# A change to a kernel

A Trainium2 kernel in raw Bass for eight cores. Each change is traced through the code before it is run; then its result is given, and at the end why.

## The inputs

From the reference program:

~~~python
D_MODEL = 1024
BATCH = 1
SEQ = 1024
DEPTH = 1
N_MEM = 256
MLSTM_HEADS = 4
MLSTM_HEAD_DIM = D_MODEL // 8
SB_HEADS = 4
SB_HEAD_DIM = D_MODEL // 16
MEM_HEADS = 4
MEM_HEAD_DIM = D_MODEL // 16
D_MLSTM = MLSTM_HEADS * MLSTM_HEAD_DIM
D_SB = SB_HEADS * SB_HEAD_DIM
D_MEMX = MEM_HEADS * MEM_HEAD_DIM
D_MIX = D_MLSTM + D_SB + D_MEMX
CONV_WIDTH = 4
CHUNK = 128
Q_BLOCK = 128
EPS = 1e-6
SPLIT_SIZES = (D_MLSTM,) * 5 + (MLSTM_HEADS, MLSTM_HEADS) + (D_SB,) * 4 + (D_MEMX,) * 2
D_IN = sum(SPLIT_SIZES)
kernel_name = "hybrid_mlstm_stickbreak_memxattn_layer"
_drawn_inputs = setup_inputs
def setup_inputs(seed: int = 0) -> dict:
    key = jax.random.key(seed)
    ks = jax.random.split(key, 16)
    f32 = jnp.float32
    nrm = lambda k, s: jax.random.normal(k, s, f32)
    return {
        "x": nrm(ks[0], (BATCH, SEQ, D_MODEL)),
        "mem": nrm(ks[1], (BATCH, N_MEM, D_MODEL)),
        "g_pre": 1.0 + 0.05 * nrm(ks[2], (D_MODEL,)),
        "w_in": nrm(ks[3], (D_MODEL, D_IN)) * D_MODEL ** -0.5,
        "conv_w": nrm(ks[4], (CONV_WIDTH, 2 * D_MLSTM)) * CONV_WIDTH ** -0.5,
        "conv_b": 0.01 * nrm(ks[5], (2 * D_MLSTM,)),
        "i_bias": 0.1 * nrm(ks[6], (MLSTM_HEADS,)),
        "f_bias": jnp.linspace(3.0, 6.0, MLSTM_HEADS, dtype=f32) + 0.1 * nrm(ks[7], (MLSTM_HEADS,)),
        "g_mlstm_head": 1.0 + 0.05 * nrm(ks[8], (D_MLSTM,)),
        "g_sb_head": 1.0 + 0.05 * nrm(ks[9], (D_SB,)),
        "g_mem_head": 1.0 + 0.05 * nrm(ks[10], (D_MEMX,)),
        "g_mem": 1.0 + 0.05 * nrm(ks[11], (D_MODEL,)),
        "w_mem_kv": nrm(ks[12], (D_MODEL, 2 * D_MEMX)) * D_MODEL ** -0.5,
        "w_out": nrm(ks[13], (D_MIX, D_MODEL)) * D_MIX ** -0.5,
        "g_post": 1.0 + 0.05 * nrm(ks[14], (D_MODEL,)),
    }
def setup_inputs(seed=0):
    import zlib
    import numpy as np
    out = dict(_drawn_inputs(seed))
    spreads = {}
    factors = {'conv_b': 21.575,
     'i_bias': 200.0,
     'g_mlstm_head': 15.199,
     'g_sb_head': 4.649,
     'g_mem_head': 4.639,
     'g_mem': 3.259}
    for name, (base, spread) in spreads.items():
        noise = np.random.default_rng([zlib.crc32(name.encode()), seed]).standard_normal(out[name].shape)
        drawn = base * np.exp(spread * noise) if base else spread * noise
        out[name] = __import__('jax').numpy.asarray(drawn.astype(out[name].dtype))
    for name, factor in factors.items():
        out[name] = (out[name] * factor).astype(out[name].dtype)
    return out
~~~

## The kernel

This version passes the check below. Parts that the changes do not touch are left out, as marked.

~~~python
from contextlib import ExitStack
import concourse.bass as bass
from concourse import mybir
ALU = mybir.AluOpType
ACT = mybir.ActivationFunctionType
AX_X = mybir.AxisListType.X
F32 = mybir.dt.float32
F32R = mybir.dt.float32r
BF16 = mybir.dt.bfloat16
NCORES = 8
P = 128
S = 1024
D = 1024
KT = D // P
NT = S // P
OWN = NT - 1
PRIOR = S - P
HALF = 512
NM = 256
H = 4
DH = 128
DA = 64
CW = 4
VW = DH + 1
HALO = 4
NQ = P + HALO
EPS = 1e-6
NEG = -1e30
C_QM, C_KM, C_VM, C_OM, C_ZM, C_IF = 0, 512, 1024, 1536, 2048, 2560
C_QS, C_KS, C_VS, C_ZS, C_QC, C_ZC = 2568, 2824, 3080, 3336, 3592, 3848
PT_CW, PT_CB, PT_GPRE, PT_GMEM, PT_GHEAD, N_PT = 0, 32, 40, 48, 56, 64
# ... lines 32 to 40 stand in the diff
             "z_m0": C_ZM, "z_m1": C_ZM + PW}
IN_PANELS = list(PANEL_COL)
# ... lines 43 to 50 stand in the diff
BANK |= {"q_sc": 0, "k_m00": 2, "k_m01": 3, "k_m10": 0, "q_m0": 2, "q_m1": 3, "k_m11": 1}
V_ORDER = [OWN] + list(range(OWN))
BANK |= {f"v_m0_{t}": (n + 2) % 4 for n, t in enumerate(V_ORDER)}
BANK |= {"q_m2": 0, "q_m3": 1, "k_m20": 2, "k_m21": 3, "z_sc": 0, "k_m30": 2, "k_m31": 3}
BANK |= {f"v_m1_{OWN}": 1, "oz0": 0}
BANK |= {f"v_m1_{t}": (1, 2, 3)[t % 3] for t in range(OWN)}
BANK |= {"oz1": 0, "out_b": 3, "out_a": 2}
# ... lines 58 to 64 stand in the diff
PASSES = ((0, 0), (1, 0), (0, 1))
CONV = [("k", 0), ("q", 0), ("q", 1), ("k", 1), ("q", 2), ("q", 3), ("k", 2), ("k", 3)]
ROUNDS = [(0, 1), (2, 3), (4, 5), (6,)]
def hybrid_block(nc, x, x_t, gate_in, mem, mem_t, params, w_in, w_ks, w_vs, w_mem, w_out, g_post, out):
    with ExitStack() as ctx:
        def sem(name):
            return ctx.enter_context(nc.semaphore(name))
        at = {"next": -(-nc.sbuf_base // 64) * 64}
        size = {F32: 4, F32R: 4, BF16: 2}
        def region(nbytes):
            base = at["next"]
            at["next"] = base + -(-nbytes // 64) * 64
            assert at["next"] <= nc.sbuf_top, (at["next"], nc.sbuf_top)
            return {"at": base, "end": at["next"], "base": base}
        def place(reg, name, shape, dt=F32):
            n = size[dt]
            for d in shape[1:]:
                n *= d
            t = nc.alloc_sbuf_tensor_at(name, shape, dt, offset=reg["at"])
            reg["at"] += -(-n // 64) * 64
            assert reg["at"] <= reg["end"], name
            return t
        def again(reg, skip=0):
            return {"at": reg["base"] + skip, "end": reg["end"]}
        PANEL = KT * PW * 4
        r_ht = region(2 * KT * S * 4)
        r_slots = [region(2 * PANEL) for _ in range(3)]
        r_kst, r_t, r_k = region(2 * PANEL), region(2 * KT * VSW * 4), region(H * S * 4)
        r_v = [region(NT * 2 * VW * 4) for _ in range(2)]
        r_bc = region(S * 4)
# ... lines 95 to 111 stand in the diff
            home = home_of(name)
# ... lines 113 to 119 stand in the diff
                n = int(home[1])
                return x_raw[:, :, PW * n:PW * n + PW]
            return w_raw_of[home][:, :, :]
        mt = place(again(r_kst), "mt", [P, 2, KT, NM], F32R)
        m_raw = place(again(r_kst, KT * NM * 4), "m_raw", [P, KT, NM])
        k_stack = place(again(r_kst), "k_stack", [P, H, S], F32R)
        xr_03 = place(again(r_slots[0]), "xr_03", [P, 4, D])
        q = again(r_t)
        sb_room = [place(q, f"sb_room{i}", [P, S]) for i in range(3)]
        k_m = place(again(r_k), "k_m", [P, H, S])
        xr_45 = place(again(r_k), "xr_45", [P, 2, D])
        k_s = place(again(r_k, 2 * S * 4), "k_s", [P, 2, S])
        ks_low = place(again(r_k, 2 * S * 4), "ks_low", [P, 2, S], F32R)
# ... lines 133 to 138 left out
        v_s = place(again(r_v[1]), "v_s", [P, NT, H * DA])
# ... lines 140 to 175 left out
        q_c = place(q, "q_c", [P, 2, P])
# ... lines 177 to 210 left out
        rso = place(r_c, "rso", [P, 1])
        ps = ctx.enter_context(nc.psum_tensor("ps", [P, 8 * HALF], F32))
        def bank(b, n=HALF, off=0, parts=P):
# ... lines 214 to 220 stand in the diff
        ident_ready, consts_ready, warm_ready = sem("ident_ready"), sem("consts_ready"), sem("warm_ready")
        ks_hi, ks_lo, hi_done, lo_done, m_hi, m_lo = (sem(n) for n in (
            "ks_hi", "ks_lo", "hi_done", "lo_done", "m_hi", "m_lo"))
        sq_act, sq_dve, means_ready, factors_ready, bc_done, bc_ready = (sem(n) for n in (
            "sq_act", "sq_dve", "means_ready", "factors_ready", "bc_done", "bc_ready"))
        norms_ready = sem("norms_ready")
        kc_copied, ks_copied, kc_scaled, ks_scaled, ks_high, ks_lowed = (sem(n) for n in (
            "kc_copied", "ks_copied", "kc_scaled", "ks_scaled", "ks_high", "ks_lowed"))
        ks_moved = [sem(f"ks_moved{h}") for h in range(H)]
        qt_ready, qt_done, q_ready, q_low = sem("qt_ready"), sem("qt_done"), sem("q_ready"), sem("q_low")
        w_hi, w_lo, w_lo_pool = sem("w_hi"), sem("w_lo"), sem("w_lo_pool")
        pj_done = sem("pj_done")
        bank_free = [sem(f"bank_free{b}") for b in range(4)]
        fabs_ready, fsoft, lf_ready, sums_done, gm_ready, gmt_done, mrow_ready = (sem(n) for n in (
            "fabs_ready", "fsoft", "lf_ready", "sums_done", "gm_ready", "gmt_done", "mrow_ready"))
        ct_done, cols_log, cols_ready, dm_masked, d_ready = (sem(n) for n in (
            "ct_done", "cols_log", "cols_ready", "dm_masked", "d_ready"))
        mem_scores_done, mx_ready, p_ready = sem("mem_scores_done"), sem("mx_ready"), sem("p_ready")
        p_turned, pct_ready, mem_sums_done = (sem(n) for n in ("p_turned", "pct_ready", "mem_sums_done"))
        z_done, k_ready, b_ready, a_ready, t_done, t_copied, av_done, os_ready = (sem(n) for n in (
            "z_done", "k_ready", "b_ready", "a_ready", "t_done", "t_copied", "av_done", "os_ready"))
        cv_scaled, cv_first, cv_sum, cv_sig, cv_out = (sem(n) for n in (
            "cv_scaled", "cv_first", "cv_sum", "cv_sig", "cv_out"))
        zsc_sig, y_sc = sem("zsc_sig"), sem("y_sc")
        ones_set = sem("ones_set")
        v_ready = [sem(f"v_ready{p}") for p in range(2)]
        kt_done, kw_ready, kv_done = sem("kt_done"), sem("kw_ready"), sem("kv_done")
        st_done, sd_ready, n_done, ns_first, cst_ready, inter_done, ns_done = (sem(n) for n in (
            "st_done", "sd_ready", "n_done", "ns_first", "cst_ready", "inter_done", "ns_done"))
        oz_sig, z_gated, g_done, y_m = (sem(n) for n in ("oz_sig", "z_gated", "g_done", "y_m"))
        yt_done, yt_high, yt_low = sem("yt_done"), sem("yt_high"), sem("yt_low")
        out_squared, res_ready = sem("out_squared"), sem("res_ready")
        self_act, self_dve, self_pool = sem("self_act"), sem("self_dve"), sem("self_pool")
        class Chain:
            def __init__(self, eng, s):
                self.eng, self.s, self.n = eng, s, 0
            def __call__(self, ins):
                ins.then_inc(self.s, 1)
# ... lines 259 to 277 left out
        def _(sp):
# ... lines 279 to 281 left out
            def panel(name, after=()):
                assert name == PANELS[len(fetched)], name
                before = [n for n in fetched if HOME[n] == HOME[name]]
                fetched.append(name)
                if before and before[-1] in LAST_USE:
                    sp.wait_ge(pj_done, G[LAST_USE[before[-1]]] + 1)
                src = (w_mem[("mem_k", "mem_v").index(name)] if name in ("mem_k", "mem_v") else w_vs if name == "v_s"
                       else w_out[int(name[3])] if name[:3] == "out" else w_in[IN_PANELS.index(name)])
                sp.dma_start(w_raw(name), src).then_inc(s_raw[HOME[name]], 16)
            fetched.append("k_s")
            for n, (k, tok) in enumerate(X_PARTS):
                sp.dma_start(x_raw[:, k, tok], x_t[k][:, tok]).then_inc(s_xt[n], 16)
            panel("mem_k")
            sp.dma_start(m_raw[:, :, :], mem_t).then_inc(s_mt, 16)
            panel("mem_v")
            panel("v_s")
            sp.dma_start(xr_45[:, :, :], x3[:, 4:6, :]).then_inc(s_x[0], 16)
            sp.dma_start(xr_67[:, :, :], x3[:, 6:8, :]).then_inc(s_x[1], 16)
            sp.dma_start(mraw[:, :, :], mem3).then_inc(s_mem, 16)
            sp.wait_ge(pj_done, G["k_s11"] + 1)
# ... lines 302 to 311 stand in the diff
                             head_part(ks_low, h)[:, h // 2, :].bitcast(F32)).then_inc(ks_moved[h], 16)
            panel("q_m0")
            panel("v_m0")
# ... lines 315 to 328 stand in the diff
            sp.dma_start(gpost[:, :], bass.AP(g_post.tensor, 0, [[0, P], [1, D]])).then_inc(s_end, 16)
            panel("out2")
            panel("out3")
            sp.wait_ge(pj_done, G["v_m1_1"] + 1)
            panel("out0")
            sp.wait_ge(pj_done, G["v_m1_3"] + 1)
            panel("out1")
            for half in range(2):
                sp.wait_ge(res_ready, half + 1)
                cs = slice(HALF * half, HALF * half + HALF)
                sp.dma_start(out[:, cs], result[:, cs]).then_inc(s_result, 16)
            sp.wait_ge(s_result, 32)
        @block.gpsimd
        def _(pool):
# ... lines 343 to 363 left out
            for name in LOW_POOL:
                pool.wait_ge(w_hi, SPLIT.index(name) + 1)
                raw, hi, lo = w_raw(name), w_part(name, 0), w_part(name, 1)
                for k in range(0, KT, 2):
                    ks = slice(k, k + 2)
                    ins = pool.tensor_tensor(lo[:, ks, :], raw[:, ks, :], hi[:, ks, :].bitcast(F32), ALU.subtract)
                ins.then_inc(w_lo_pool, 1)
        @block.tensor
        def _(pe):
            htp, mtp = (ht[:, 0], ht[:, 1]), (mt[:, 0], mt[:, 1])
            def wait_high(name):
                pe.wait_ge(w_hi, SPLIT.index(name) + 1)
            def wait_low(name):
                if name in LOW_POOL:
                    pe.wait_ge(w_lo_pool, LOW_POOL.index(name) + 1)
                else:
                    pe.wait_ge(w_lo, SPLIT.index(name) + 1)
            def open_group(name):
                before = [n for n in GROUPS[:G[name]] if BANK[n] == BANK[name]]
# ... lines 383 to 395 stand in the diff
                if first == 0:
# ... lines 397 to 418 stand in the diff
            for _ in range(WARM_UP):
                last = pe.matmul(bank(7, P), ident[:, :], ident[:, :], start=True, stop=True)
            last.then_inc(warm_ready, 1)
            def keys_of(half, a, first, end):
                features(f"k_s{half}{a}", "k_s", a, slice(HALF * half, HALF * half + HALF), first, end)
            def keys_low(n):
                pe.wait_ge(ks_lo, n + 1)
                for half in range(2):
# ... lines 427 to 434 stand in the diff
                        for a in range(2):
                            keys_of(half, a, 2 * k + i, 2 * k + i + 1)
# ... lines 437 to 439 left out
            for half in range(2):
                for a in range(2):
                    keys_of(half, a, LOW + 4, 3 * KT)
            pe.wait_ge(m_lo, KT)
            for n in range(2):
                features(f"mem_k{n}", "mem_k", n, slice(0, NM), src=mtp)
            for t in range(2):
                tokens(f"mem_v{t}", ("mem_v",), t, mtp)
# ... lines 448 to 455 left out
            def gate_sums():
                pe.wait_ge(lf_ready, 1)
                pe.wait_ge(consts_ready, 1)
                pe.matmul(bank(7, OWN * H, H), tri[:, 0, :], lf[:, 0:OWN, :], start=True, stop=False,
                          skip_group_check=True)
                pe.matmul(bank(7, OWN * H), ones[:, :], lf_behind[:, :, :], start=False, stop=False,
                          skip_group_check=True)
                pe.matmul(bank(7, H, NT * H), tri[:, 1, :], lf[:, OWN, :], start=False, stop=True,
                          skip_group_check=True).then_inc(sums_done, 1)
# ... lines 465 to 476 left out
            def maxima_turned():
                pe.wait_ge(gm_ready, 1)
                pe.transpose(bank(7, P, 0, H), gm[:, :], ident[:, :])
                pe.transpose(bank(7, P, P, H), la[:, OWN, :], ident[:, :]).then_inc(gmt_done, 1)
# ... lines 481 to 502 left out
            def sb_turn(h, part):
                pe.wait_ge(a_ready, h + 1)
                if h or part:
                    pe.wait_ge(t_copied, 2 * h + part)
# ... lines 507 to 512 left out
            def sb_values(h):
# ... lines 514 to 519 left out
                last.then_inc(av_done, 1)
            def own_queries(m):
                b, panel, a = open_group(f"q_m{m}"), f"q_m{m // 2}", m % 2
                tok = slice(PRIOR - HALO, S)
# ... lines 524 to 531 left out
                last.then_inc(pj_done, 1)
# ... lines 533 to 558 left out
            def own_scores(p):
                for a in (2 * p, 2 * p + 1):
                    pe.wait_ge(cv_out, max(conv_no("k", a), conv_no("q", a)))
                if p == 0:
                    pe.wait_ge(t_copied, 2 * H)
                else:
                    pe.wait_ge(yt_high, 2)
                    pe.wait_ge(yt_low, 2)
                for n, h in enumerate((2 * p, 2 * p + 1)):
                    last = pe.matmul(bank(6, P, P * n), k_m[:, h, PRIOR:S], q_m[:, h, :], start=True, stop=True)
                last.then_inc(st_done, 1)
# ... lines 570 to 595 left out
            def add_state(p, r):
# ... lines 597 to 601 left out
                for j, t in enumerate(ROUNDS[r]):
                    for i in range(2):
                        last = pe.matmul(bank(5, VW, VW * i), kw[:, r % 2, 2 * j + i, :], v_m[p][:, t, i, :],
                                         start=(t == 0 and i == 0), stop=(t == OWN - 1 and i == 1),
                                         skip_group_check=True)
# ... lines 607 to 619 left out
            def turn_m(p):
# ... lines 621 to 624 left out
                else:
                    pe.wait_ge(sd_ready, 2)
                for n in range(2):
# ... lines 628 to 634 stand in the diff
            key_part(0, 0, 1)
            maxima_turned()
            mem_scores()
# ... lines 638 to 663 left out
            def values(p, t):
                for part in range(3):
                    token_part(f"v_m{p}_{t}", f"v_m{p}", t, part)
# ... lines 667 to 694 left out
            own_scores(0)
            turn_keys(0, 3)
            add_state(0, 2)
            key_part(2, 1, 1)
# ... lines 699 to 712 stand in the diff
            turn_keys(1, 0)
            values(1, 3)
            turn_keys(1, 1)
            add_state(1, 0)
            values(1, 4)
            turn_keys(1, 2)
            add_state(1, 1)
# ... lines 720 to 749 stand in the diff
                    for n, (i, j) in enumerate(PASSES):
                        ins = pe.matmul(bank(BANK["out_a"]), y_part(k, i), htp[j][:, k, 0:HALF],
                                        start=(first and k == ks[0] and n == 0),
                                        stop=(last_of_all and k == ks[-1] and n == 2))
                return ins
# ... lines 755 to 757 left out
            open_group("out_a")
            wait_low("out1")
            output_a(early, True, False)
            open_group("out_b")
            wait_low("out3")
# ... lines 763 to 767 left out
            output_b([2, 3], False, True).then_inc(pj_done, 1)
            output_a([2, 3], False, True).then_inc(pj_done, 1)
        @block.scalar
        def _(act):
            chain = Chain(act, self_act)
# ... lines 773 to 781 stand in the diff
                assert name == SPLIT[len(raised)], name
                raised.append(name)
                act.wait_ge(s_raw[HOME[name]], 16 * sum(HOME[n] == HOME[name] and n != "k_s"
                                                        for n in PANELS[:PANELS.index(name) + 1]))
                func(w_part(name, 0), w_raw(name), ACT.Copy).then_inc(w_hi, 1)
            def x_high(n):
                k, tok = X_PARTS[n]
                act.wait_ge(s_xt[n], 16)
                func(ht[:, 0, k, tok], x_raw[:, k, tok], ACT.Copy, scale=pt[:, PT_GPRE + k:PT_GPRE + k + 1]
                     ).then_inc(hi_done, 1)
            def copy_group(name, dst, n, copied, count):
                act.wait_ge(pj_done, G[name] + 1)
                func(dst, bank(BANK[name], n), ACT.Copy).then_inc(copied, 1)
                act.wait_ge(copied, count)
                act.sem_inc(bank_free[BANK[name]], 1)
            def squares(src, t):
                chain(func(ps[:, 4 * HALF:6 * HALF], src, ACT.Square, accum_out=ssx[:, t:t + 1]))
# ... lines 799 to 814 stand in the diff
                func(mt[:, 0, k, :], m_raw[:, k, :], ACT.Copy, scale=pt[:, PT_GMEM + k:PT_GMEM + k + 1]
                     ).then_inc(m_hi, 1)
            for half in range(2):
                for a in range(2):
                    copy_group(f"k_s{half}{a}", k_s[:, a, HALF * half:HALF * half + HALF], HALF, ks_copied,
                               2 * half + a + 1)
            high("mem_v")
            high("v_s")
            act.wait_ge(s_x[0], 16)
            squares(xr_45[:, 0, :], 4)
            for n in range(2):
                copy_group(f"mem_k{n}", k_c[:, n, :], NM, kc_copied, n + 1)
# ... lines 827 to 830 left out
            for n in range(2):
                copy_group(f"mem_v{n}", v_c[:, n, :], NM, kc_copied, n + 3)
            act.wait_ge(s_x[2], 16)
            squares(xr_03[:, 0, :], 0)
            squares(xr_03[:, 2, :], 2)
            act.wait_ge(means_ready, 1)
# ... lines 837 to 844 stand in the diff
            for h in range(H):
                act.wait_ge(ks_scaled, h // 2 + 1)
                func(head_part(k_stack, h)[:, h, :], head_part(k_s, h)[:, h // 2, :], ACT.Copy).then_inc(ks_high, 1)
# ... lines 848 to 851 left out
            own_rs = rsx[:, OWN:OWN + 1]
            act.wait_ge(pj_done, G["q_sc"] + 1)
            b = BANK["q_sc"]
            for i in range(2):
                func(q_twice[:, :, i, :], bank(b, PW).rearrange("p (h e) -> p h e", h=H), ACT.Copy, scale=own_rs)
            func(sq[:, 0:PW], bank(b, PW, PW), ACT.Copy, scale=own_rs).then_inc(qt_ready, 1)
# ... lines 858 to 861 left out
            func(q_c[:, :, :].rearrange("p m t -> p (m t)"), bank(4, PW), ACT.Copy).then_inc(q_ready, 1)
# ... lines 863 to 875 left out
            def conv_first(kind, a):
                src, first, dst, c = conv_tile(kind, a)
# ... lines 878 to 880 left out
            def conv_sigmoid(kind, a):
                src, first, dst, c = conv_tile(kind, a)
                act.wait_ge(cv_sum, conv_no(kind, a))
                func(src[:, first:], dst, ACT.Sigmoid).then_inc(cv_sig, 1)
            z = ps[:, 4 * HALF:6 * HALF]
            def sb_keep(h):
                act.wait_ge(z_done, h + 1)
                if h >= 2:
                    act.wait_ge(av_done, h - 1)
# ... lines 890 to 894 left out
            def copy_values(p, n, t):
                name = f"v_m{p}_{t}"
                act.wait_ge(pj_done, G[name] + 1)
                func(v_m[p][:, t, :, 0:DH], bank(BANK[name], PW).rearrange("p (h e) -> p h e", h=2), ACT.Copy,
                     scale=rsx[:, t:t + 1]).then_inc(v_ready[p], 1)
                act.wait_ge(v_ready[p], n + 1)
                act.sem_inc(bank_free[BANK[name]], 1)
            def turned_shares(part):
                act.wait_ge(p_turned, part + 1)
                func(pc_t[:, HALF * part:HALF * part + HALF], bank(6), ACT.Copy).then_inc(pct_ready, 1)
# ... lines 905 to 933 left out
            copy_values(0, 0, V_ORDER[0])
            conv_sigmoid("q", 0)
            conv_sigmoid("q", 1)
            copy_values(0, 1, V_ORDER[1])
            high("k_m1")
            for n, t in enumerate(V_ORDER[2:4]):
                copy_values(0, n + 2, t)
            conv_sigmoid("k", 1)
# ... lines 942 to 949 stand in the diff
            conv_first("q", 2)
            conv_first("q", 3)
            conv_sigmoid("q", 2)
            conv_sigmoid("q", 3)
            high("o_m0")
            conv_first("k", 2)
            act.wait_ge(pj_done, G["z_sc"] + 1)
            func(gates[:, HALF:D], bank(BANK["z_sc"]), ACT.Sigmoid, scale=own_rs).then_inc(zsc_sig, 1)
            conv_sigmoid("k", 2)
            high("z_m0")
# ... lines 960 to 966 stand in the diff
                act.wait_ge(pj_done, G[f"oz{p}"] + 1)
                if p:
                    act.wait_ge(z_gated, 1)
# ... lines 970 to 976 stand in the diff
            copy_values(1, 3, V_ORDER[3])
            high("out3")
            copy_values(1, 4, V_ORDER[4])
# ... lines 980 to 987 stand in the diff
            turned_high(3, yt_m[1], PW, 2)
            act.wait_ge(pj_done, G["out_b"] + 1)
            func(bank(4), bank(BANK["out_b"]), ACT.Square, accum_out=sso[:, 0:1]).then_inc(out_squared, 1)
            act.wait_ge(pj_done, G["out_a"] + 1)
            func(bank(5), bank(BANK["out_a"]), ACT.Square, accum_out=sso[:, 1:2]).then_inc(out_squared, 1)
# ... lines 993 to 997 left out
        def _(dve):
# ... lines 999 to 1003 left out
            def x_low(n):
                k, tok = X_PARTS[n]
                dve.wait_ge(hi_done, n + 1)
                dve.scalar_tensor_tensor(out=ht[:, 1, k, tok], in0=x_raw[:, k, tok],
                                         scalar=pt[:, PT_GPRE + k:PT_GPRE + k + 1],
                                         in1=ht[:, 0, k, tok].bitcast(F32), op0=ALU.mult, op1=ALU.subtract
                                         ).then_inc(lo_done, 1)
            lowered = []
            def low(name):
                assert name == SPLIT[len(lowered)], name
                lowered.append(name)
                dve.wait_ge(w_hi, SPLIT.index(name) + 1)
                dve.tensor_tensor(w_part(name, 1), w_raw(name), w_part(name, 0).bitcast(F32), ALU.subtract
                                  ).then_inc(w_lo, 1)
            dve.wait_ge(s_par, 16)
            for n, (k, tok) in enumerate(X_PARTS):
# ... lines 1020 to 1026 stand in the diff
            low("mem_k")
            for k in range(KT):
                dve.wait_ge(m_hi, k + 1)
# ... lines 1030 to 1032 left out
            low("mem_v")
# ... lines 1034 to 1036 left out
            low("v_s")
# ... lines 1038 to 1049 left out
            def low_part_of_keys(h):
                dve.wait_ge(ks_high, h + 1)
                dve.tensor_tensor(head_part(ks_low, h)[:, h // 2, :], head_part(k_s, h)[:, h // 2, :],
                                  head_part(k_stack, h)[:, h, :].bitcast(F32), ALU.subtract).then_inc(ks_lowed, 1)
            def values_scaled(t):
                dve.wait_ge(pj_done, G[f"v_s{t}"] + 1)
                b = BANK[f"v_s{t}"]
                dve.tensor_scalar(gt[:, t, :], bank(b, GW, PW), rsx[:, t:t + 1], None, ALU.mult)
                chain(dve.tensor_scalar(v_s[:, t, :], bank(b, PW), rsx[:, t:t + 1], None, ALU.mult))
                dve.sem_inc(bank_free[b], 1)
            for t in range(4):
# ... lines 1061 to 1069 stand in the diff
                dve.tensor_tensor(k_s[:, m, :], k_s[:, m, :], rs_bc[:, :], ALU.mult).then_inc(ks_scaled, 1)
            values_scaled(6)
            low_part_of_keys(0)
            values_scaled(7)
# ... lines 1074 to 1089 left out
            for h in range(H):
                ins = dve.tensor_tensor_scan(lf_behind[:, ::-1, h], ones[:, 0:OWN], lf[:, OWN - 1::-1, h], 0.0,
                                             ALU.mult, ALU.add)
            ins.then_inc(lf_ready, 1)
# ... lines 1094 to 1106 left out
            dve.tensor_tensor(la[:, OWN, :], la[:, OWN, :], bank(7, H, NT * H), ALU.subtract).then_inc(gm_ready, 1)
# ... lines 1108 to 1127 left out
            dve.tensor_copy(cols[:, NT + 1, :], la[:, OWN, :]).then_inc(cols_log, 1)
            dve.tensor_tensor(dm[:, :, :], bank(7).rearrange("p (h t) -> p h t", h=H),
                              maskd[:, :].unsqueeze(1).broadcast_to([P, H, P]), ALU.add).then_inc(dm_masked, 1)
            def conv_scale(kind, a):
                src = conv_tile(kind, a)[0]
                if kind == "q":
                    b = BANK[f"q_m{a}"]
                    dve.wait_ge(pj_done, G[f"q_m{a}"] + 1)
# ... lines 1136 to 1138 left out
                    dve.tensor_tensor(src, src, rs_bc[:, PRIOR - HALO:S], ALU.mult).then_inc(cv_scaled, 1)
                else:
                    b = BANK[f"k_m{a}0"]
                    dve.wait_ge(pj_done, G[f"k_m{a}1"] + 1)
                    dve.tensor_tensor(src, ps[:, b * HALF:b * HALF + S], rs_bc[:, :], ALU.mult).then_inc(cv_scaled, 1)
# ... lines 1144 to 1146 left out
            def conv_taps(kind, a):
                src, first, dst, c = conv_tile(kind, a)
                width = S if kind == "k" else NQ
                dve.wait_ge(cv_first, conv_no(kind, a))
                for j in (2, 1, 0):
# ... lines 1152 to 1154 left out
                    ins = dve.scalar_tensor_tensor(out=o, in0=src[:, max(first - back, 0):width - back], scalar=w,
# ... lines 1156 to 1158 left out
                ins.then_inc(cv_sum, 1)
            def conv_gate(kind, a):
                src, first, dst, c = conv_tile(kind, a)
                dve.wait_ge(cv_sig, conv_no(kind, a))
                dve.scalar_tensor_tensor(out=dst, in0=dst, scalar=DH ** -0.5 if kind == "k" else 1.0,
                                         in1=src[:, first:], op0=ALU.mult, op1=ALU.mult).then_inc(cv_out, 1)
# ... lines 1165 to 1173 left out
            def sb_turned(h, part):
                dve.wait_ge(t_done, 2 * h + part + 1)
                if part == 0:
                    dve.wait_ge(a_ready, h + 1)
                dve.tensor_copy(share_of(h)[:, HALF * part:HALF * part + HALF], bank(6)).then_inc(t_copied, 1)
# ... lines 1179 to 1208 left out
            dve.wait_ge(av_done, H)
# ... lines 1210 to 1249 left out
            def pair_sums(p):
                hs = slice(2 * p, 2 * p + 2)
                dve.wait_ge(inter_done, p + 1)
                for n in range(2):
                    h = 2 * p + n
                    ins = dve.scalar_tensor_tensor(out=ns[:, h, :], in0=bank(7, VW, VW * n),
                                                   scalar=cols[:, OWN, h:h + 1], in1=ns[:, h, :], op0=ALU.mult,
                                                   op1=ALU.add)
                ins.then_inc(ns_done, 1)
# ... lines 1259 to 1283 left out
            def pair_out(p):
                for n in range(2):
                    h = 2 * p + n
                    ins = dve.scalar_tensor_tensor(out=gates[:, P * h:P * h + P], in0=ns[:, h, 0:DH],
                                                   scalar=cf4[:, h:h + 1], in1=sq[:, P * h:P * h + P], op0=ALU.mult,
                                                   op1=ALU.mult)
                ins.then_inc(y_m, 1)
            def turned_low(n, dst, width, first):
                dve.wait_ge(yt_high, n)
                for m in range(width // P):
                    ins = dve.scalar_tensor_tensor(out=dst[1][:, m, :], in0=bank(6, P, P * m),
                                                   scalar=pt[:, PT_GHEAD + first + m:PT_GHEAD + first + m + 1],
# ... lines 1296 to 1303 stand in the diff
            conv_scale("q", 2)
            conv_scale("q", 3)
            weighted_keys(0, 2)
# ... lines 1307 to 1309 left out
            low("v_m1")
# ... lines 1311 to 1320 left out
            chain(dve.scalar_tensor_tensor(out=gates[:, HALF:D], in0=bank(BANK["z_sc"]), scalar=own_rs,
                                           in1=gates[:, HALF:D], op0=ALU.mult, op1=ALU.mult))
            dve.sem_inc(bank_free[BANK["z_sc"]], 1)
# ... lines 1324 to 1330 left out
                              ).then_inc(y_sc, 1)
            conv_scale("k", 3)
            low("z_m0")
# ... lines 1334 to 1344 stand in the diff
            turned_low(2, yt_m[0], PW, 0)
            weighted_keys(1, 3)
            decayed_scores(1)
# ... lines 1348 to 1353 left out
            turned_low(3, yt_m[1], PW, 2)
# ... lines 1355 to 1366 left out
def kernel(**inputs):
# ... lines 1368 to 1373 left out
    def panels(w, cols, n):
# ... lines 1375 to 1411 left out
~~~

## The check

Each version is built for the chip and then run in the instruction-level simulator with its race detector on. The run must end, and the outputs must be finite and agree with the reference within bounds. A version can fail by a data race, a semaphore race, a deadlock, NaN or inf, wrong values, a read of memory that it has not written, or a refusal by the build. The simulator fills memory that was never written with NaN and refuses most reads of bytes that still belong to an earlier tile.

## Change 1, to the kernel above

~~~diff
--- before.py
+++ after.py
@@ -32,9 +32,9 @@
 PW = 256
 GW = 2 * H
 VSW = PW + GW
-HOME = {"k_s": "S0", "mem_k": "S1", "mem_v": "S2", "v_s": "T", "k_m0": "S1", "q_s": "S2", "q_c": "S0", "q_m0": "S2",
-        "v_m0": "S0", "k_m1": "S1", "q_m1": "S2", "z_c": "K", "z_s": "T", "v_m1": "S0", "o_m0": "S2", "z_m0": "K",
-        "o_m1": "T", "z_m1": "S1", "out2": "S2", "out3": "K", "out0": "H0", "out1": "H1"}
+HOME = {"k_s": "S0", "mem_k": "S1", "mem_v": "S2", "v_s": "T", "k_m0": "S1", "q_c": "S2", "q_s": "S0", "q_m0": "S2",
+        "v_m0": "S0", "k_m1": "S1", "q_m1": "S2", "z_s": "K", "z_c": "T", "v_m1": "S0", "o_m0": "S2", "z_m0": "K",
+        "z_m1": "T", "o_m1": "S1", "out2": "S2", "out3": "K", "out0": "H0", "out1": "H1"}
 PANELS = list(HOME)
 PANEL_COL = {"k_s": C_KS, "q_s": C_QS, "q_c": C_QC, "k_m0": C_KM, "k_m1": C_KM + PW, "q_m0": C_QM, "q_m1": C_QM + PW,
              "z_s": C_ZS, "z_c": C_ZC, "v_m0": C_VM, "v_m1": C_VM + PW, "o_m0": C_OM, "o_m1": C_OM + PW,
@@ -43,8 +43,8 @@
 LAST_USE = {"k_s": "k_s11", "mem_k": "mem_k1", "mem_v": "mem_v1", "v_s": "v_s7", "k_m0": "k_m11", "q_s": "q_sc", "q_c": "q_sc",
             "q_m0": "q_m1", "v_m0": "v_m0_6", "k_m1": "k_m31", "q_m1": "q_m3", "z_s": "z_sc", "z_c": "z_sc",
             "o_m0": "oz0", "z_m0": "oz0"}
-SPLIT = ["mem_k", "mem_v", "v_s", "k_m0", "q_s", "q_c", "q_m0", "v_m0", "k_m1", "q_m1", "z_c", "z_s", "v_m1",
-         "o_m0", "z_m0", "o_m1", "z_m1", "out2", "out3", "out0", "out1"]
+SPLIT = ["mem_k", "mem_v", "v_s", "k_m0", "q_c", "q_s", "q_m0", "v_m0", "k_m1", "q_m1", "z_s", "z_c", "v_m1",
+         "o_m0", "z_m0", "z_m1", "o_m1", "out2", "out3", "out0", "out1"]
 LOW_POOL = ["out2", "out3", "out0", "out1"]
 BANK = {"k_s00": 0, "k_s01": 1, "k_s10": 2, "k_s11": 3, "mem_k0": 0, "mem_k1": 1, "mem_v0": 2, "mem_v1": 3}
 BANK |= {f"v_s{t}": t % 4 for t in range(NT)}
@@ -58,7 +58,8 @@
 GROUPS = list(BANK)
 G = {name: n for n, name in enumerate(GROUPS)}
 X_PARTS = [(0, slice(0, HALF)), (0, slice(HALF, S))] + [(k, slice(0, S)) for k in range(1, KT)]
-WARM_UP = 24
+KS_PARTS = [slice(0, 1), slice(1, 2), slice(2, 4), slice(4, 6), slice(6, 8)]
+WARM_UP = 20
 LOW = 2 * KT
 WEIGHTS_STAY = [(0, i, k) for k in range(KT) for i in range(2)] + [(1, 0, k) for k in range(KT)]
 WEIGHTS_MOVE = [(i, 0, k) for k in range(KT) for i in range(2)] + [(0, 1, k) for k in range(KT)]
@@ -95,17 +96,15 @@
         r_c = {"at": at["next"], "end": nc.sbuf_top}
         ht = place(r_ht, "ht", [P, 2, KT, S], F32R)
         x_raw = place(again(r_ht, KT * S * 4), "x_raw", [P, KT, S])
-        w_hi_of, w_lo_of, w_raw_of = {}, {}, {}
-        def panel_at(home, reg, name, width=PW):
-            n = KT * width * 4
-            w_hi_of[home] = place(again(reg), f"{name}_hi", [P, KT, width], F32R)
-            w_lo_of[home] = place(again(reg, n), f"{name}_lo", [P, KT, width], F32R)
-            w_raw_of[home] = place(again(reg, n), f"{name}_raw", [P, KT, width])
-        for i in range(3):
-            panel_at(f"S{i}", r_slots[i], f"w{i}")
-        panel_at("VS", r_t, "wvs", VSW)
-        panel_at("T", r_t, "wt")
-        panel_at("K", r_kst, "wk")
+        HOMES = ("S0", "S1", "S2", "K", "T")
+        w_regions = (*r_slots, r_kst, r_t)
+        homes = place({"at": r_slots[0]["base"], "end": r_t["end"]}, "w", [P, len(HOMES), 2, KT, PW], F32R)
+        w_raw_of = {home: place(again(reg, PANEL), f"w_raw_{home}", [P, KT, PW]) for home, reg in zip(HOMES, w_regions)}
+        wvs = place(again(r_t), "wvs", [P, 2, KT, VSW], F32R)
+        w_raw_of["VS"] = place(again(r_t, KT * VSW * 4), "wvs_raw", [P, KT, VSW])
+        def two_panels(names, i, k):
+            a, b = (HOMES.index(HOME[n]) for n in names)
+            return homes[:, a:b + 1:b - a, i, k, :]
         def home_of(name):
             return "VS" if name == "v_s" else HOME[name]
         def w_part(name, i):
@@ -113,7 +112,7 @@
             if home[0] == "H":
                 n = int(home[1])
                 return ht[:, i, :, PW * n:PW * n + PW]
-            return (w_hi_of, w_lo_of)[i][home][:, :, :]
+            return wvs[:, i, :, :] if home == "VS" else homes[:, HOMES.index(home), i, :, :]
         def w_raw(name):
             home = home_of(name)
             if home[0] == "H":
@@ -214,7 +213,7 @@
             return ps[0:parts, b * HALF + off:b * HALF + off + n]
         s_par, s_gate, s_end, s_result, s_mt, s_mem = (sem(n) for n in (
             "s_par", "s_gate", "s_end", "s_result", "s_mt", "s_mem"))
-        s_ks = [sem(f"s_ks{i}") for i in range(KT // 2)]
+        s_ks = [sem(f"s_ks{i}") for i in range(len(KS_PARTS))]
         s_xt = [sem(f"s_xt{i}") for i in range(KT + 1)]
         s_x = [sem(f"s_x{i}") for i in range(3)]
         s_raw = {home: sem(f"s_raw_{home}") for home in ("S0", "S1", "S2", "T", "K", "H0", "H1", "H2")}
@@ -302,10 +301,10 @@
             sp.dma_start(xr_03[:, :, :], x3[:, 0:4, :]).then_inc(s_x[2], 16)
             sp.dma_start(gate_par[:, :], gate_in).then_inc(s_gate, 16)
             panel("k_m0")
-            panel("q_s")
+            panel("q_c")
             sp.wait_ge(sq_act, 5)
             sp.wait_ge(sq_dve, 5)
-            panel("q_c")
+            panel("q_s")
             for h in range(H):
                 sp.wait_ge(ks_lowed, h + 1)
                 sp.dma_start(head_part(k_stack, h + 1)[:, h, :].bitcast(F32),
@@ -315,14 +314,14 @@
             panel("k_m1")
             panel("q_m1")
             sp.wait_ge(z_done, H)
+            panel("z_s")
+            sp.wait_ge(av_done, H)
             panel("z_c")
-            sp.wait_ge(av_done, H)
-            panel("z_s")
             panel("v_m1")
             panel("o_m0")
             panel("z_m0")
+            panel("z_m1")
             panel("o_m1")
-            panel("z_m1")
             sp.wait_ge(kv_done, len(ROUNDS))
             sp.wait_ge(n_done, 1)
             sp.dma_start(x_own[:, :], x[PRIOR:S, :]).then_inc(s_end, 16)
@@ -383,13 +382,14 @@
                 if before:
                     pe.wait_ge(*release_of(before[-1]))
                 return BANK[name]
-            def product(dst, stat, move, passes, panel, first=0, end=3 * KT):
+            def product(dst, stat, move, passes, panels, first=0, end=3 * KT):
                 for n in range(first, end):
                     i, j, k = passes[n]
-                    if n == 0 and panel != "k_s":
-                        wait_high(panel)
-                    if n == LOW and panel != "k_s":
-                        wait_low(panel)
+                    for panel in panels:
+                        if n == 0 and panel != "k_s":
+                            wait_high(panel)
+                        if n == LOW and panel != "k_s":
+                            wait_low(panel)
                     last = pe.matmul(dst, stat(i, k), move(j, k), start=(n == 0), stop=(n == 3 * KT - 1))
                 return last
             def features(name, panel, a, tok, first=0, end=3 * KT, src=htp):
@@ -397,22 +397,27 @@
                     open_group(name)
                 last = product(bank(BANK[name], tok.stop - tok.start),
                                lambda i, k: w_part(panel, i)[:, k, P * a:P * a + P],
-                               lambda j, k: src[j][:, k, tok], WEIGHTS_STAY, panel, first, end)
+                               lambda j, k: src[j][:, k, tok], WEIGHTS_STAY, (panel,), first, end)
                 if end == 3 * KT:
                     last.then_inc(pj_done, 1)
                 return last
             def tokens(name, panels, t, src=htp):
                 open_group(name)
-                for a, panel in enumerate(panels):
-                    n = VSW if panel == "v_s" else PW
-                    last = product(bank(BANK[name], n, PW * a), lambda i, k: src[i][:, k, P * t:P * t + P],
-                                   lambda j, k: w_part(panel, j)[:, k, 0:n], WEIGHTS_MOVE, panel)
-                last.then_inc(pj_done, 1)
+                n = VSW if panels == ("v_s",) else PW
+                product(bank(BANK[name], n), lambda i, k: src[i][:, k, P * t:P * t + P],
+                        lambda j, k: w_part(panels[0], j)[:, k, 0:n], WEIGHTS_MOVE, panels).then_inc(pj_done, 1)
+            def own_tokens(name, panels, first=0, end=3 * KT):
+                if first == 0:
+                    open_group(name)
+                last = product(bank(BANK[name]).rearrange("p (a n) -> p a n", a=2), lambda i, k: htp[i][:, k, PRIOR:S],
+                               lambda j, k: two_panels(panels, j, k), WEIGHTS_MOVE, panels, first, end)
+                if end == 3 * KT:
+                    last.then_inc(pj_done, 1)
             def token_part(name, panel, t, part):
                 if part == 0:
                     open_group(name)
                 last = product(bank(BANK[name], PW), lambda i, k: htp[i][:, k, P * t:P * t + P],
-                               lambda j, k: w_part(panel, j)[:, k, :], WEIGHTS_MOVE, panel, KT * part, KT * part + KT)
+                               lambda j, k: w_part(panel, j)[:, k, :], WEIGHTS_MOVE, (panel,), KT * part, KT * part + KT)
                 if part == 2:
                     last.then_inc(pj_done, 1)
             pe.wait_ge(ident_ready, 1)
@@ -427,8 +432,7 @@
                     for a in range(2):
                         keys_of(half, a, LOW + 2 * n, LOW + 2 * n + 2)
             for k in range(KT):
-                if k % 2 == 0:
-                    pe.wait_ge(ks_hi, k // 2 + 1)
+                pe.wait_ge(ks_hi, 1 + max(n for n, ks in enumerate(KS_PARTS) if ks.start <= k))
                 for i, ready in enumerate((hi_done, lo_done)):
                     for half in range(2):
                         pe.wait_ge(ready, k + 2 if k else half + 1)
@@ -628,7 +632,7 @@
                     c = P * (2 * p + n)
                     last = pe.transpose(bank(6, P, P * n), gates[:, c:c + P], ident[:, :])
                 last.then_inc(yt_done, 1)
-            tokens("q_sc", ("q_s", "q_c"), OWN)
+            own_tokens("q_sc", ("q_s", "q_c"))
             key_part(0, 0, 0)
             gate_sums()
             queries_turned()
@@ -699,14 +703,14 @@
             own_values(0)
             add_state(0, 3)
             key_part(2, 1, 2)
-            tokens("z_sc", ("z_s", "z_c"), OWN)
+            own_tokens("z_sc", ("z_s", "z_c"))
             inter(0)
             for half in range(2):
                 for part in range(3):
                     key_part(3, half, part)
             values(1, OWN)
             turn_sc()
-            tokens("oz0", ("o_m0", "z_m0"), OWN)
+            own_tokens("oz0", ("o_m0", "z_m0"))
             values(1, 0)
             values(1, 1)
             values(1, 2)
@@ -720,30 +724,25 @@
             turn_m(0)
             values(1, 5)
             turn_keys(1, 3)
+            own_scores(1)
+            token_part("v_m1_6", "v_m1", 6, 0)
             add_state(1, 2)
-            own_scores(1)
-            values(1, 6)
-            open_group("oz1")
-            tokens_of = lambda a, panel, first, end: product(
-                bank(BANK["oz1"], PW, PW * a), lambda i, k: htp[i][:, k, PRIOR:S],
-                lambda j, k: w_part(panel, j)[:, k, :], WEIGHTS_MOVE, panel, first, end)
-            tokens_of(0, "o_m1", 0, KT)
+            token_part("v_m1_6", "v_m1", 6, 1)
+            token_part("v_m1_6", "v_m1", 6, 2)
+            own_tokens("oz1", ("o_m1", "z_m1"), 0, KT)
             add_state(1, 3)
             own_values(1)
-            tokens_of(0, "o_m1", KT, LOW)
+            own_tokens("oz1", ("o_m1", "z_m1"), KT, LOW)
             inter(1)
-            tokens_of(0, "o_m1", LOW, 3 * KT)
-            tokens_of(1, "z_m1", 0, 3 * KT).then_inc(pj_done, 1)
+            own_tokens("oz1", ("o_m1", "z_m1"), LOW)
             def y_part(k, i):
                 return yt_sc[i][:, k - H, :] if k >= H else yt_m[k // 2][i][:, k % 2, :]
             def output_b(ks, first, last_of_all):
                 for k in ks:
                     for n, (i, j) in enumerate(PASSES):
-                        for a, panel in enumerate(("out2", "out3")):
-                            ins = pe.matmul(bank(BANK["out_b"], PW, PW * a), y_part(k, i), w_part(panel, j)[:, k, :],
-                                            start=(first and k == ks[0] and n == 0 and a == 0),
-                                            stop=(last_of_all and k == ks[-1] and n == 2 and a == 1),
-                                            skip_group_check=True)
+                        ins = pe.matmul(bank(BANK["out_b"]).rearrange("p (a n) -> p a n", a=2), y_part(k, i),
+                                        two_panels(("out2", "out3"), j, k), start=(first and k == ks[0] and n == 0),
+                                        stop=(last_of_all and k == ks[-1] and n == 2))
                 return ins
             def output_a(ks, first, last_of_all):
                 for k in ks:
@@ -773,9 +772,9 @@
             def func(dst, src, f, **kwargs):
                 return act.activation(dst, src, f, **kwargs)
             act.dma_start(pt[:, :], params).then_inc(s_par, 16)
-            for n in range(KT // 2):
-                ks = slice(2 * n, 2 * n + 2)
-                act.dma_start(w_raw("k_s")[:, ks, :], w_ks[n]).then_inc(s_ks[n], 16)
+            for n, ks in enumerate(KS_PARTS):
+                src = w_ks[ks.start // 2][:, ks.start % 2:ks.start % 2 + ks.stop - ks.start, :]
+                act.dma_start(w_raw("k_s")[:, ks, :], src).then_inc(s_ks[n], 16)
             act.preload_act_table_set("natural_log_exp_and_others")
             raised = []
             def high(name):
@@ -799,16 +798,18 @@
                 act.sem_inc(sq_act, 1)
             def keys_high(n):
                 act.wait_ge(s_ks[n], 16)
-                ks = slice(2 * n, 2 * n + 2)
+                ks = KS_PARTS[n]
                 func(w_part("k_s", 0)[:, ks, :], w_raw("k_s")[:, ks, :], ACT.Copy).then_inc(ks_hi, 1)
             keys_high(0)
             act.wait_ge(s_par, 16)
-            for n in range(3):
-                x_high(n)
-            for n in range(1, KT // 2):
+            x_high(0)
+            x_high(1)
+            keys_high(1)
+            x_high(2)
+            for n in range(2, len(KS_PARTS)):
                 keys_high(n)
-                x_high(2 * n + 1)
-                x_high(2 * n + 2)
+                x_high(2 * n - 1)
+                x_high(2 * n)
             high("mem_k")
             act.wait_ge(s_mt, 16)
             for k in range(KT):
@@ -837,8 +838,8 @@
             chain(func(rsx[:, :], rsx[:, :], ACT.Ln))
             func(rsx[:, :], rsx[:, :], ACT.Exp, scale=-0.5).then_inc(factors_ready, 1)
             high("k_m0")
+            high("q_c")
             high("q_s")
-            high("q_c")
             act.wait_ge(bc_done, 1)
             func(rs_bc[:, :], ps[:, 4 * HALF:6 * HALF], ACT.Copy).then_inc(bc_ready, 1)
             func(rm_bc[:, :], bank(6, NM), ACT.Copy).then_inc(bc_ready, 1)
@@ -942,8 +943,8 @@
             high("q_m1")
             for n, t in enumerate(V_ORDER[4:6]):
                 copy_values(0, n + 4, t)
+            high("z_s")
             high("z_c")
-            high("z_s")
             for n, t in enumerate(V_ORDER[6:]):
                 copy_values(0, n + 6, t)
             high("v_m1")
@@ -960,7 +961,7 @@
             norm_factors(1, slice(0, 2 * H + 2))
             act.preload_act_table_set("sigmoid_and_others")
             conv_first("k", 3)
-            high("o_m1")
+            high("z_m1")
             copy_values(1, 0, V_ORDER[0])
             turned_high(1, yt_sc, HALF, H)
             def gate_sigmoid(p):
@@ -970,7 +971,7 @@
                 func(og[:, :], bank(BANK[f"oz{p}"]), ACT.Sigmoid, scale=own_rs).then_inc(oz_sig, 1)
             conv_sigmoid("k", 3)
             gate_sigmoid(0)
-            high("z_m1")
+            high("o_m1")
             copy_values(1, 1, V_ORDER[1])
             high("out2")
             copy_values(1, 2, V_ORDER[2])
@@ -980,8 +981,8 @@
             high("out0")
             copy_values(1, 5, V_ORDER[5])
             turned_high(2, yt_m[0], PW, 0)
+            copy_values(1, 6, V_ORDER[6])
             high("out1")
-            copy_values(1, 6, V_ORDER[6])
             copy_values(1, 7, V_ORDER[7])
             gate_sigmoid(1)
             norm_factors(2, slice(2 * H + 2, 3 * H))
@@ -1020,7 +1021,7 @@
                 x_low(n)
                 if k and k % 2 == 0 or k == KT - 1:
                     m = k // 2 - 1 if k < KT - 1 else k // 2
-                    dve.wait_ge(ks_hi, m + 1)
+                    dve.wait_ge(ks_hi, m + 2)
                     ks = slice(2 * m, 2 * m + 2)
                     dve.tensor_tensor(w_part("k_s", 1)[:, ks, :], w_raw("k_s")[:, ks, :],
                                       w_part("k_s", 0)[:, ks, :].bitcast(F32), ALU.subtract).then_inc(ks_lo, 1)
@@ -1061,9 +1062,9 @@
                 values_scaled(t)
             low("k_m0")
             values_scaled(4)
+            low("q_c")
+            values_scaled(5)
             low("q_s")
-            values_scaled(5)
-            low("q_c")
             dve.wait_ge(bc_ready, 1)
             dve.wait_ge(ks_copied, 4)
             for m in range(2):
@@ -1296,8 +1297,8 @@
                                                    in1=dst[0][:, m, :].bitcast(F32), op0=ALU.mult, op1=ALU.subtract)
                 ins.then_inc(yt_low, 1)
             low("q_m1")
+            low("z_s")
             low("z_c")
-            low("z_s")
             dve.wait_ge(cols_ready, 1)
             weighted_keys(0, 0)
             weighted_keys(0, 1)
@@ -1334,11 +1335,11 @@
             conv_taps("k", 3)
             turned_low(1, yt_sc, HALF, H)
             conv_gate("k", 3)
-            low("o_m1")
+            low("z_m1")
             gate_pair(0)
             pair_factors(0)
             pair_out(0)
-            low("z_m1")
+            low("o_m1")
             weighted_keys(1, 0)
             weighted_keys(1, 1)
             weighted_keys(1, 2)
~~~

### Trace

1. The diff in order.
 - `HOME`/`SPLIT`: q_c to S2, q_s to S0, z_s to K, z_c to T, z_m1 to T, o_m1 to S1.
 - `KS_PARTS` has five pieces; `WARM_UP` is 20.
 - One SBUF tensor `homes` replaces the hi/lo tensors; `two_panels`, `wvs` and a new `w_part` go with it.
 - `s_ks` has five semaphores; the SP order follows the new panels.
 - `product` takes several panels; `own_tokens` writes 512 columns. `ks_hi` waits change.
 - q_sc, z_sc, oz0, oz1 and out_b use paired panels. `own_scores(1)` and v_m1_6 part 0 precede `add_state(1, 2)`.
 - ACT: key split, swapped `high` calls, `copy_values(1, 6, ...)` before `high("out1")`.
 - DVE: `ks_hi` wait is `m + 2`; `low` calls are swapped.

2. Does `homes` lie on its five regions? PANEL = 8·256·4 = 8192 bytes. Three slots and r_kst take 16384 each, and r_t takes 2·8·264·4 = 16896. The regions are allocated consecutively in the order slots, kst, t, which is `HOMES` S0, S1, S2, K, T. The tensor needs 5·16384 = 81920 of 82432 bytes. Home n starts at 16384·n, hi at +0 and lo at +8192; raw is also at +8192, as before. `wvs` has lo at 8·264·4 = 8448, the offset of its raw view. All agree.

3. Does `homes[:, a:b + 1:b - a, i, k, :]` select two panels in the right order? q_s, q_c: 0:3:2 gives 0, 2. z_s, z_c: 3:5:1 gives 3, 4. o_m0, z_m0: 2:4:1 gives 2, 3. o_m1, z_m1: 1:5:3 gives 1, 4. out2, out3 gives 2, 3. Every pair has a < b, so column half 0 is still the first panel. The largest step is 3·4096 = 12288 elements, below the 16-bit field limit. Partitions stay in dim 0, N is 2·256 = 512 and the fp32 output is one 2 KiB bank. The operand is legal by the Trainium skill's matmul and PSUM pages.

4. Accumulation: q_sc formerly had two sequential groups in one bank. Now n = 0 starts all 512 columns and n = 23 stops them. oz1 is split 0..8, 8..16, 16..24, with `add_state(1, 3)` on bank 5 and `inter(1)` on bank 7 between, while oz1 is bank 0. By the skill's PSUM page, `first_mm` clears only its own bank, so partial sums survive. out_b starts only at its first k and first pass, covering both halves. No stale or lost sum.

5. Does each home get overwritten too early?
 - S0: q_s waits k_s11, and its `panel` stands after `sq_act` 5 and `sq_dve` 5, which guard xr_03. v_m0 then waits q_sc.
 - S2: q_c waits mem_v1; q_m0 waits q_sc.
 - K: z_s follows `z_done` H, the last use of k_stack; z_m0 waits z_sc; out3 waits oz0.
 - T: z_c follows `av_done` H, the guard z_s had there; z_m1 waits z_sc.
 - S1: o_m1 waits k_m31.
 Each replacement enters a home at the position and under the wait its predecessor had. The tenants at lines 133 to 138 are unseen, but the S2 fetch position did not move.

6. Orders and asserts: SP issues k_m0, q_c, q_s, q_m0, v_m0, k_m1, q_m1, z_s, z_c, v_m1, o_m0, z_m0, z_m1, o_m1, matching `PANELS`. The changed `high` and `low` calls follow `SPLIT`. `s_raw` counts: q_c in S2 waits 32, q_s in S0 waits 16 because k_s is excluded, z_m1 in T waits 48 (v_s, z_c, z_m1), and o_m1 in S1 waits 64 (mem_k, k_m0, k_m1, o_m1). Every count equals the transfers issued. DRAM sources use `IN_PANELS`, built from the unchanged `PANEL_COL`.

7. Key pieces. Sources: piece 0 takes w_ks[0] 0:1, piece 1 takes w_ks[0] 1:2, piece 2 takes w_ks[1] 0:2, and piece 4 takes w_ks[3] 0:2. PE waits: k=0 needs 1, k=1 needs 2, k=2 and 3 need 3, k=4 needs 4, k=7 needs 5. DVE overwrites raw with lo for m=0 (k 0:2) after `ks_hi` 2, meaning pieces 0 and 1; m=3 waits 5. ACT has therefore finished reading the aliased raw bytes. ACT's x calls are 0, 1, 2, then 3,4 / 5,6 / 7,8: all nine.

8. Could waiting for both panels at n=0 deadlock? For oz1, PE needs `w_hi` of o_m1. ACT does `high("o_m1")` after `gate_sigmoid(0)` and before `copy_values(1, 1, ...)`, on which PE already depends much earlier. DVE's `low("o_m1")` precedes `weighted_keys(1, 0)`, also consumed earlier by PE. For z_sc, z_c needs only `av_done` H, which PE earned before. q_sc needs lows that DVE makes without q_sc. No cycle.

9. Does moving `own_scores(1)` ahead of `add_state(1, 2)` block? It waits `yt_high` 2 and `yt_low` 2. ACT reaches `turned_high(2)` after copying tile 4, projected before `turn_m(0)`. DVE reaches `turned_low(2)` after `weighted_keys(1, 2)`, whose kw slot 0 was last used by `add_state(1, 0)`; its keys were turned before. Only `weighted_keys(1, 3)` follows, with slot 1 freed by `add_state(1, 1)`. So neither needs `add_state(1, 2)`. Its writes go to bank 6, guarded by those two waits; `add_state` is on bank 5.

10. v_m1_6 is on bank 1 after v_m1_3, whose copy (`copy_values(1, 4, V_ORDER[4])`) ACT makes before `turned_high(2)`. Tile 5, which `add_state(1, 2)` uses with tile 4, is copied right after `turned_high(2)`; it needs only v_m1_5, projected earlier. `high("out1")` before the tile 6 copy depends on SP's wait for v_m1_3, already past. Group completions stay v_m1_6, oz1, out_b, out_a, so the `G` counts hold. The wait lines 597 to 601 are omitted; the printed dependencies give no cycle.

11. out1's hi and raw land in ht columns 256:512, tiles 2 and 3. The last reads are v_m1_2 and v_m1_3, and SP waits for the latter. The own tile reads columns 896:1024, so moved oz1 work does not meet these writes.

12. Strided moving reads pass over homes between the two panels, for example S2 and K during oz1 while out2 and out3 are prepared. The pattern names only S1 and T bytes, so no real conflict exists.

13. The riskiest new access is the paired read from `homes`. It is closed in `product` by the `for panel in panels` waits at n=0 and n=LOW, for out_b by `wait_low("out3")`, and by the region order of step 2. The moved scores are closed by `yt_high`/`yt_low`. The forecast is a pass, with leftover risk in omitted lines.

Verdict before the run: it passes the check (chance of passing: 84 in 100).

### Result

The version passed the check. It also gave the right result on a Trainium2 chip.

## Why change 1 passed

A near version read memory that it had not written, or went out of bounds:

~~~text
RuntimeError: Attempt to read data for sbuf tensor homes_69 (id: 26) accessed memory that's potentially conflicting with
  - w0_hi_51 (line 84, 
~~~

From that version to this one:

~~~diff
--- before.py
+++ after.py
@@ -97,17 +97,10 @@
         ht = place(r_ht, "ht", [P, 2, KT, S], F32R)
         x_raw = place(again(r_ht, KT * S * 4), "x_raw", [P, KT, S])
-        w_hi_of, w_lo_of, w_raw_of = {}, {}, {}
-        def panel_at(home, reg, name, width=PW):
-            n = KT * width * 4
-            w_hi_of[home] = place(again(reg), f"{name}_hi", [P, KT, width], F32R)
-            w_lo_of[home] = place(again(reg, n), f"{name}_lo", [P, KT, width], F32R)
-            w_raw_of[home] = place(again(reg, n), f"{name}_raw", [P, KT, width])
-        for i in range(3):
-            panel_at(f"S{i}", r_slots[i], f"w{i}")
-        panel_at("VS", r_t, "wvs", VSW)
-        panel_at("T", r_t, "wt")
-        panel_at("K", r_kst, "wk")
         HOMES = ("S0", "S1", "S2", "K", "T")
-        homes = place({"at": r_slots[0]["base"], "end": r_t["end"]}, "homes", [P, len(HOMES), 2, KT, PW], F32R)
+        w_regions = (*r_slots, r_kst, r_t)
+        homes = place({"at": r_slots[0]["base"], "end": r_t["end"]}, "w", [P, len(HOMES), 2, KT, PW], F32R)
+        w_raw_of = {home: place(again(reg, PANEL), f"w_raw_{home}", [P, KT, PW]) for home, reg in zip(HOMES, w_regions)}
+        wvs = place(again(r_t), "wvs", [P, 2, KT, VSW], F32R)
+        w_raw_of["VS"] = place(again(r_t, KT * VSW * 4), "wvs_raw", [P, KT, VSW])
         def two_panels(names, i, k):
             a, b = (HOMES.index(HOME[n]) for n in names)
@@ -120,5 +113,5 @@
                 n = int(home[1])
                 return ht[:, i, :, PW * n:PW * n + PW]
-            return (w_hi_of, w_lo_of)[i][home][:, :, :]
+            return wvs[:, i, :, :] if home == "VS" else homes[:, HOMES.index(home), i, :, :]
         def w_raw(name):
             home = home_of(name)
~~~

The change could most easily have broken at the paired read. `two_panels` reads weights from `homes`, so the latest writer of those bytes must have written them through `homes`.

Here it did. `high` and `low` write through `w_part`, which now returns `homes[:, HOMES.index(home), i, :, :]`. `v_s` is written and read through `wvs`. DMA fills the raw tensors, which are read under their own names before the low half covers them.

The addresses also agree. Home n starts at 16384·n, with the low half at +8192. `homes` takes 81920 of the 82432 bytes from slot 0 to the end of `r_t`.

The near version had the same `homes` view for reading, but `w_part` still returned `w_hi_of`/`w_lo_of`. Its message names the read of `homes_69` and the conflicting `w0_hi_51`. The pair is likely `own_tokens("q_sc", ...)` reading S0 after `high("q_s")` wrote it as `w0_hi`. The message supplies the deciding rule: the simulator refuses most reads, this one among them, while their bytes still belong to another tensor, even at the same address. Whether that version's values would be right on the chip was not run. The result given for this version includes a correct run on the chip.

The trace in hindsight. Step 2 decided the addresses and step 13 named the right access, but neither asked under which tensor name `high` and `low` write, which is what the near version failed on.

Step 9 is false in "Only `weighted_keys(1, 3)` follows": `decayed_scores(1)` and `turned_low(3, ...)` follow too. That is harmless to its argument, since both come after `turned_low(2, ...)`.

Step 5 rested partly on the left-out lines 133 to 138. Steps 9 and 10 rested on unprinted waits in `weighted_keys` and `add_state`. The pass settles for the simulator that no cycle or refused read arises there.

To carry over. When a change adds one wide view over several existing SBUF tensors, check that the latest writer of the bytes read through it writes them through that same tensor, besides checking that the addresses agree.
